# A change to a kernel

A Trainium2 kernel in raw Bass. Each change is traced through the code before it is run; then its result is given, and at the end why.

## The inputs

From the reference program:

~~~python
D_MODEL = 1024
BATCH = 1
SEQ = 512
DEPTH = 2
RG_WIDTH = D_MODEL // 2
RG_BLOCKS = 8
RG_BLOCK = RG_WIDTH // RG_BLOCKS
CONV_WIDTH = 4
RG_C = 8.0
GLA_HEADS = 4
GLA_VDIM = D_MODEL // 2
GLA_KDIM = GLA_VDIM // 2
GLA_HK = GLA_KDIM // GLA_HEADS
GLA_HV = GLA_VDIM // GLA_HEADS
GLA_LOWRANK = 16
GLA_GATE_TAU = 16.0
GLA_CHUNK = 64
EVEN_IN = 2 * RG_WIDTH + 2 * GLA_KDIM + 2 * GLA_VDIM + GLA_LOWRANK
MIX_WIDTH = RG_WIDTH + GLA_VDIM
FOX_HEADS = 16
FOX_HD = D_MODEL // FOX_HEADS
FOX_BLOCK = 128
ODD_IN = 4 * D_MODEL + FOX_HEADS
D_FF = 4 * D_MODEL
N_EVEN = (DEPTH + 1) // 2
N_ODD = DEPTH // 2
ALPHA = (2 * DEPTH) ** 0.25
BETA = (8 * DEPTH) ** -0.25
LN_EPS = 1e-5
RMS_EPS = 1e-6
HEAD_DIM = 64
ATTN_SCALE = HEAD_DIM ** -0.5
ROPE_THETA = 10000.0
Q_BLOCK = 128
NEG_INF = -1e30
NORM_EPS = 1e-6
A_HEADS = D_MODEL // (4 * HEAD_DIM)
A_KV_HEADS = max(1, A_HEADS // 2)
A_WINDOW = 128
B_HEADS = D_MODEL // (4 * HEAD_DIM)
B_KV_HEADS = 1
CMP_STRIDE = 16
SLC_LEN = 64
def setup_inputs(seed=0):
    out = dict(first_inputs(seed))
    for name, value in second_inputs(seed + 1).items():
        if name != "x":
            out[name + "_2"] = value
    return out
def setup_inputs(seed=0):
    import zlib
    import numpy as np
    out = dict(_drawn_inputs(seed))
    spreads = {}
    factors = {'ev_conv_b': 3.51,
     'ev_rg_ba': 54.325,
     'ev_rg_bx': 37.568,
     'ev_gla_w_up': 3.088,
     'ev_gla_b_up': 8.0,
     'ev_gla_norm_g': 6.621,
     'od_b_f': 37.488,
     'od_q_norm_g': 8.0,
     'od_k_norm_g': 8.0,
     'mlp_b1': 3.945,
     'mlp_b2': 2.772,
     'ada_b_2': 3.769,
     'attn_sinks_2': 8.0,
     'cmp_k_w1_2': 4.316,
     'cmp_k_w2_2': 4.387,
     'cmp_pe_k_2': 8.0,
     'cmp_pe_v_2': 8.0,
     'gdn_norm_2': 2.7}
    for name, (base, spread) in spreads.items():
        noise = np.random.default_rng([zlib.crc32(name.encode()), seed]).standard_normal(out[name].shape)
        drawn = base * np.exp(spread * noise) if base else spread * noise
        out[name] = jnp.asarray(drawn.astype(out[name].dtype))
    for name, factor in factors.items():
        out[name] = (out[name] * factor).astype(out[name].dtype)
    return out
~~~

## The kernel

This version passes the check below. Parts that the changes do not touch are left out, as marked.

~~~python
import collections
import numpy as np
import concourse.bass as bass
from concourse import mybir
from concourse.alu_op_type import AluOpType as ALU
P = 128
D = 1024
T = 512
KT = D // P
NTB = T // P
RING = 4
NSPLIT = 3
# ... lines 13 to 20 left out
GLA_CH = 64
# ... lines 22 to 27 left out
HALF = 16
# ... lines 29 to 35 left out
        self.at, self.n = {}, 0
# ... lines 37 to 39 left out
CONST = Columns([("ident", 128), ("ones", 128), ("mean", 128), ("mean4", 128), ("one64", 128), ("mean64", 128), ("tri", 128),
# ... lines 41 to 51 left out
    def put(name, a, rows=P):
# ... lines 53 to 123 left out
        for n, key in enumerate(keys):
# ... lines 125 to 133 left out
        for half in range(2):
# ... lines 135 to 150 left out
    for half in range(2):
# ... lines 152 to 181 left out
    for key in panel_keys():
# ... lines 183 to 186 left out
    first = np.stack([[panels_of(np.asarray(i[name][l])) for name in ("cmp_k_w1_2", "cmp_v_w1_2")] for l in range(L2)])
# ... lines 188 to 201 left out
    rows = lambda v: np.broadcast_to(v[None, :], (P, v.shape[0]))
# ... lines 203 to 211 left out
        for i, key in enumerate(panels):
# ... lines 213 to 217 left out
        for half in range(2):
# ... lines 219 to 242 left out
    for hp in range(KT):
# ... lines 244 to 256 left out
    def step(self, name, by=1):
        sem = self.sem(name)
        self.value[name] += by
        return sem, by
    def mark(self, name, *event, by=1):
        sem = self.sem(name)
        self.value[name] += by
        self.also(name, *event)
        return sem, by
    def also(self, name, *event):
        assert event not in self.made, event
        self.made[event] = (name, self.value[name])
    def last(self, name):
        return self.sem(name), self.value[name]
    def at(self, *event):
        if not self.table:
            return self.sem("unknown"), 1
        name, value = self.table[event]
        return self.sem(name), value
def build(nc, io, table):
    ev = Ledger(nc, table)
    at, mark, step, last = ev.at, ev.mark, ev.step, ev.last
    v, s, g, pe, sp = nc.vector, nc.scalar, nc.gpsimd, nc.tensor, nc.sync
    B = [nc.alloc_psum_tensor(f"bank{k}", [P, 512], F32) for k in range(8)]
    KEYS = panel_keys()
    PANELS = {}
    for n, key in enumerate(KEYS):
# ... lines 284 to 290 left out
    UHI = sb_alias("in_high", nc.sbuf_base, [P, KT, T], F32R)
    ULO = sb("in_low", [P, KT, T], F32R)
    U2 = sb_alias("work_2", nc.sbuf_base, [P, KT, T], F32)
    M = sb("mixer_out", [P, KT, T])
    H = sb("hidden", [P, 32, T])
    HSPLIT = sb_alias("hidden_split", nc.sbuf_base, [P, 2, HALF, T], F32R)
# ... lines 297 to 307 left out
    COL = sb("columns", [P, 256])
    PB = sb("probs", [P, 3, T])
    PT = sb("probs_T", [P, 2, T])
    TMP = sb("tmp", [P, 2, T + 3])
    def const(name, rows=P):
        c, w = CONST.at[name]
        return C[0:rows, c:c + w]
    def vec1(name, a=0, b=None, rows=P):
        c, w = VEC1.at[name]
        return V1[0:rows, c + a:c + (w if b is None else b)]
# ... lines 318 to 321 left out
    ident, ones = const("ident"), const("ones")
# ... lines 323 to 328 left out
    blk = lambda b: slice(b * P, b * P + P)
    chunk = lambda c: slice(c * 64, c * 64 + 64)
    r4 = lambda ap: ap.rearrange("p (b c) -> p b c", b=NTB)
    over = lambda ap: ap.rearrange("p (a c) -> p a c", a=1).broadcast_to([P, 2 * NTB, 64])
    r8 = lambda ap: ap.rearrange("p (n c) -> p n c", n=2 * NTB)
    half = lambda z: slice(64 * z, 64 * z + 64)
    wide = lambda a, n=4: H[:, a:a + n, :].rearrange("p a t -> p (a t)")
    u = lambda k: U[:, k, :]
    mix = lambda k: M[:, k, :]
    u_split = lambda k: (UHI[:, k, :], ULO[:, k, :])
    h_split = lambda k: (HSPLIT[:, 0, k, :], HSPLIT[:, 1, k, :])
# ... lines 340 to 346 left out
    def ahead(key):
        turn = split_turn[PANELS[key][-1]]
        i = turn + NSPLIT - 1
        for l in range(L2):
            if turn < hyb_turn(l):
                i = min(i, hyb_turn(l))
# ... lines 353 to 360 stand in the diff
    PBC = PB[:, :, :].rearrange("p a t -> p (a t)")
    conv_tile = lambda m: TMP[:, m, :] if m < 2 else PBC[:, (m - 2) * (T + 3):(m - 1) * (T + 3)]
    rg_bank = lambda m: (B[2], B[3], B[0], B[1])[m]
    LS = COL[:, 64:68]
    ket = H[:, KET:KET + 2, :].rearrange("p (b x) t -> p b (x t)", b=1)[:, 0, :].rearrange("p (b k) -> p b k", b=NTB)
    vt = H[:, VT:VT + 4, :]
    att = [H[:, XR + z, :] for z in range(2)]
# ... lines 368 to 420 left out
    def fox_items():
        items = []
        for hp in range(KT):
            q, k_ = (fox_tile(hp, z) for z in (0, 1))
# ... lines 425 to 433 left out
    def hyb_items(l):
        items = []
        add, mul, c0 = const("cmp_add"), const("cmp_mul"), CONST.at["band"][0]
        for hp in range(2):
            for b in range(NTB):
                lo = max(0, b - 1)
# ... lines 440 to 447 left out
        for hp in range(2):
# ... lines 449 to 468 left out
        for pair in range(2):
# ... lines 470 to 491 left out
    def hidden_ready(event, n, k, a=0):
        return (*event, a + n - 2) if k == 0 else (*event, a + n - 1) if k == n - 1 else None
    def tensor_program():
# ... lines 495 to 520 left out
        def gemm(key, x, ktiles=KT, ready=None, idle=0):
            bank = gemm_bank(key)
            busy(bank, idle)
            k = 0
            for n in PANELS[key]:
                z = split_turn[n] % NSPLIT
                pe.wait_ge(*at("low", n))
                for j in range(min(KT, ktiles - k)):
                    if ready is not None and ready(k) is not None:
                        pe.wait_ge(*at(*ready(k)))
                    cols = slice(j * P, j * P + P)
                    high, low = x(k)
                    pe.matmul(bank[:, :], WHI[:, z, cols], high, start=(k == 0), stop=False)
                    pe.matmul(bank[:, :], WHI[:, z, cols], low, start=False, stop=False)
                    ins = pe.matmul(bank[:, :], WLO[:, z, cols], high, start=False, stop=(k == ktiles - 1))
                    k += 1
                ins.then_inc(*mark("panels_used", "used", n))
            ev.also("panels_used", "gemm", key)
        def gemm_some(key, a, b, ready=None):
# ... lines 540 to 544 left out
            for j in range(a, b):
# ... lines 546 to 548 left out
                high, low = u_split(j)
# ... lines 550 to 556 left out
        def gemm_pair(keys, x, ready, between=lambda k: None, idle=5):
# ... lines 558 to 562 left out
            for k in range(KT + 2):
                between(k)
                for bank, n, j in zip(banks, used, (k, k - 2)):
# ... lines 566 to 570 left out
                    high, low = x(j)
# ... lines 572 to 577 left out
        def gemm_tok(name, panels, per, width, event, banks, between=lambda i: None):
# ... lines 579 to 610 left out
        def mean_of_sums(bank, event, total, tiles, ready):
            pe.wait_ge(*at("partial", *event))
            pe.matmul(bank[:, :], const("mean"), total, start=True, stop=False, skip_group_check=True)
            for z in range(2):
                pe.wait_ge(*at(*ready(KT - 2 + z)))
# ... lines 616 to 620 left out
        def ln_shift(i):
            pe.wait_ge(*at("ln_sum4", i))
            ins = pe.matmul(B[2][:, :], const("mean4"), LN_SUM, start=True, stop=True)
# ... lines 624 to 628 left out
        def layer_norm(i):
            pe.wait_ge(*at("ln_part", i))
            pe.matmul(B[2][:, :], const("mean"), LN_SUM, start=True, stop=False, skip_group_check=True)
            pe.wait_ge(*at("res", i, KT - 1))
            ins = pe.matmul(B[2][:, :], const("mean"), X[:, KT - 1, :], start=False, stop=True, skip_group_check=True)
            ins.then_inc(*mark("tensor_means", "ln_mean", i))
            pe.wait_ge(*at("ln_added", i, KT - 2))
            pe.matmul(B[3][:, :], const("mean"), LN_SQUARES, start=True, stop=False, skip_group_check=True)
# ... lines 637 to 648 stand in the diff
                mean_of_sums(B[2], ("ln_mean", i), M[:, 0, :], (X[:, KT - 2, :], X[:, KT - 1, :]), lambda k: ("res", i, k))
        def mlp(l, i):
            for half in range(2):
                if half == 0:
                    gemm_pair([("up", l, 0, 0), ("up", l, 0, 1)], u_split, lambda k: ("norm_out", "ln", i - 1, k),
                              idle=10 if i == 3 else 5)
                for j in range(2 if half == 0 else 0, HALF):
                    gemm(("up", l, half, j), u_split)
                for m in range(KT):
                    gemm(("down", l, half, m), h_split, HALF, ready=lambda k: hidden_ready(("up_low", l, half), HALF, k) if m == 0 else None)
                    if half and m == 4:
                        ln_shift(i)
        def even():
            gemm_eight()
            gemm(("zl",), u_split)
# ... lines 664 to 708 stand in the diff
                    hp, ho = h // 2, 64 * (h % 2)
                    col = kv_col(c, hp)
# ... lines 711 to 718 stand in the diff
                banks = gla_banks(hp)
                for e in range(2):
                    h = 2 * hp + e
                    for b in range(NTB):
                        for y in range(2):
                            for z in range(2):
                                o = 64 * z
                                pe.matmul(banks[z][half(y), e * 256 + b * 64:e * 256 + b * 64 + 64],
                                          vt[o:o + 64, b, h * P + 64 * y:h * P + 64 * y + 64],
                                          att[e][o:o + 64, b * P + hp * 64:b * P + hp * 64 + 64], start=True, stop=True)
                for c in range(8):
                    for y in range(2):
# ... lines 731 to 743 stand in the diff
                ins = pe.matmul(B[2 + h][:, :], ones, H[:, RT + h, :], start=True, stop=True)
                ins.then_inc(*mark("tensor_even", "gla_norm", h))
        def paired_attention(name, items, probs, turn_banks, slots, begin, fill, out_free):
            n = len(items) // 2
            for d in range(slots):
# ... lines 749 to 761 left out
                if 2 <= d <= n + 1:
                    out_free(d - 2)
                    pair = [(items[i], PT[0:min(P, items[i]["width"]), i % 2, :]) for i in (2 * d - 4, 2 * d - 3)]
# ... lines 765 to 940 left out
        def delta_step(l, name, *which):
# ... lines 942 to 1052 left out
            elif name == "decayed":
# ... lines 1054 to 1056 left out
                for h in range(GH):
                    for z in range(2):
                        pe.matmul(scan_o(h)[half(z), :], state[c % 2][:, h, half(z)], H[:, h, chunk(c)], start=(h < 2),
                                  stop=False, skip_group_check=True)
            elif name == "kv":
# ... lines 1062 to 1065 left out
                if c < 7:
                    for h, w, y in pairs:
                        ins = pe.matmul(scan_kv(h)[half(y), :], H[half(w), KDEC + h, chunk(2 * b + y)], VN[half(w), h // 2, :],
                                        start=True, stop=True)
                    ins.then_inc(*mark("tensor_gdn", "scan_kv", l, c))
                for h, w, y in pairs:
                    ins = pe.matmul(scan_o(h)[half(y), :], VN[half(w), h // 2, half(y)],
# ... lines 1073 to 1081 stand in the diff
        fox()
        project(lambda m: ("fox_out", m), 2, lambda k: ("fox_low", k))
        layer_norm(2)
# ... lines 1085 to 1092 left out
    def vector_program():
        prepared = 0
        def low(n):
            z = split_turn[n] % NSPLIT
            v.wait_ge(*at("high", n))
            v.tensor_tensor(WLO[:, z, :], ring[:, n % RING, :], WHI[:, z, :].bitcast(F32),
                            ALU.subtract).then_inc(*mark("weights_low", "low", n))
        def modulation(n, col):
            w = ring[:, n % RING, :]
            v.wait_ge(landed[n % RING], 16 * (n // RING + 1))
            if col in (0, 96):
                v.wait_ge(*at("silu_c", col // 96))
            v.tensor_tensor_reduce(w, w, SC[:, :], 1.0, vec1("ada_b", col, col + 1), ALU.mult, ALU.add,
                                   MODS[:, col:col + 1]).then_inc(*mark("modulations", "ada", col))
        def prepare(upto):
            nonlocal prepared
            while prepared < upto:
                n = prepared
                prepared += 1
                if KEYS[n][0] == "ada":
                    modulation(n, KEYS[n][1])
                elif n in split_turn:
                    low(n)
        def softplus_neg(sem, out, x, tmp, event):
            v.wait_ge(*at("softplus", event))
            v.tensor_scalar(out, x, 0.0, None, ALU.min).then_inc(*step(sem))
            v.wait_ge(*last(sem))
            v.tensor_tensor(out, tmp, out, ALU.subtract).then_inc(*mark(sem, "softplus_neg", event))
            v.wait_ge(*last(sem))
        def conv4(sem, src, tile, wcol, bias, event):
# ... lines 1123 to 1217 left out
        def norm_split(event, gain, shift, root, ready=None):
# ... lines 1219 to 1234 left out
        def input_low(k, src, high, event):
            v.wait_ge(*at(*high))
            v.tensor_tensor(ULO[:, k, :], src, UHI[:, k, :].bitcast(F32), ALU.subtract).then_inc(
                *mark("vector_norm", *event))
# ... lines 1239 to 1274 left out
        def project(key, i, mod):
            for m in range(KT):
                if i == 0:
                    residual(key(m), i, m, ("res", i, m))
                    partial_sum("residual", M[:, 0, :], lambda k: X[:, k, :], m, ("ln_mean", i))
                    continue
                if m == KT - 1:
                    ln_add(i, 6)
                if m < 5:
                    residual(key(m), i, m, ("res", i, m))
                else:
                    prepare(ahead(key(m)))
                    v.wait_ge(*at("evicted", key(m)))
                    v.wait_ge(*at("ln_pre", i, m))
                    v.tensor_tensor(X[:, m, :], X[:, m, :], TMP[:, m % 2, 0:T], ALU.add).then_inc(
                        *mark("residual", "res", i, m))
                ln_sum4(i, m)
                ln_shift(i, m, ALPHA)
                ln_adds(i, m)
        def even():
            sem = "vector_even"
            v.memset(TMP[:, :, 0:3], 0.0).then_inc(*step(sem))
            for m in (2, 3):
                v.memset(conv_tile(m)[:, 0:3], 0.0).then_inc(*(mark(sem, "conv_edge") if m == 3 else step(sem)))
            softplus_neg(sem, LS, vec1("rg_lam"), COL[:, 68:72], "rg_lam")
            v.tensor_scalar(LS, LS, -8.0, None, ALU.mult).then_inc(*mark(sem, "rg_log"))
            prepare(ahead(("first", KT - 1)))
            for m in range(4):
                if m:
                    prepare(ahead((("zl",), ("v", 0), ("v", 1))[m - 1]))
# ... lines 1305 to 1353 stand in the diff
            for z in range(2):
                v.copy_predicated(att[z].rearrange("p (n t) -> p n t", n=8), mask8,
                                  B[4 + z][:, :].rearrange("p (n t) -> p n t", n=8)).then_inc(*step(sem))
            v.wait_ge(*at("gla_kv"))
            v.memset(ST[:, 0, :, :], 0.0).then_inc(*step(sem))
            for c in range(7):
                v.wait_ge(*last(sem))
                for hp in range(2):
                    col = kv_col(c, hp)
                    ins = v.scalar_tensor_tensor(ST[:, c + 1, hp, :], ST[:, c, hp, :],
# ... lines 1364 to 1398 stand in the diff
                c = 8 * (d % 4)
                if d < n:
                    for z in range(2):
                        i = 2 * d + z
                        it, w = items[i], items[i]["width"]
                        bias(i)
# ... lines 1405 to 1407 left out
                        v.tensor_tensor_reduce(probs[i % 4][:, 0:w], B[2 + z][:, 0:w], it["mask"], -1.0, it.get("least", 3.0e38),
                                               ALU.add, ALU.min, COL[:, c + z:c + z + 1]).then_inc(*mark(sem, *name, "max", i))
                fill(d, 0)
                if d < n:
                    it, tot = items[2 * d], COL[:, c + 2:c + 4]
                    if it.get("sink") is not None:
                        v.wait_ge(*at(*name, "sink", 2 * d + 1))
                        v.tensor_tensor(tot, tot, COL[:, c + 4:c + 6], ALU.add).then_inc(*step(sem))
# ... lines 1416 to 1424 left out
                    for z in range(1 if scalar_scales(name, it) else 2):
                        i, t1 = 2 * d + z, COL[:, c + 2 + z:c + 3 + z]
                        it, p = items[i], probs[i % 4][:, 0:items[i]["width"]]
                        if it.get("valid") is not None:
                            v.scalar_tensor_tensor(p, p, t1, it["valid"], ALU.mult, ALU.mult).then_inc(
                                *mark(sem, *name, "probs", i))
                        else:
                            v.tensor_scalar(p, p, t1, None, ALU.mult).then_inc(*mark(sem, *name, "probs", i))
                fill(d, 1)
                if 1 <= d <= n:
                    i = 2 * d - 1
                    w, bank = items[i]["width"], turn_banks[i % len(turn_banks)]
                    rows, cols = min(P, w), P * -(-w // P)
                    v.wait_ge(*at(*name, "turns", i))
                    v.tensor_copy(PT[0:rows, 1, 0:cols], bank[0:rows, 0:cols]).then_inc(*mark(sem, *name, "turned", i))
                if d >= 2:
                    end(d - 2)
        def fox():
# ... lines 1443 to 1462 left out
            def bias(i):
# ... lines 1464 to 1778 left out
    def scalar_program():
# ... lines 1780 to 1786 left out
        def prepare(upto):
            nonlocal prepared
            while prepared < upto:
                n = prepared
                prepared += 1
                if n in split_turn:
                    high(n)
        def evict(key, dst, func=ACT.Copy, view=lambda z: z, **kw):
            prepare(ahead(key))
            s.wait_ge(*at("gemm", key))
            s.activation(dst, view(B_of(key)[:, :]), func, **kw).then_inc(*mark("scalar_evict", "evicted", key))
# ... lines 1798 to 1802 left out
        def input_high(k, src, ready, event):
            s.wait_ge(*at(*ready))
            s.activation(UHI[:, k, :], src, ACT.Copy).then_inc(*mark("scalar_norm", *event))
        def exp_ln_tables():
            s.add_instruction(mybir.InstLoadActFuncSet(name=nc.get_next_instruction_name(), ins=[], outs=[],
                                                       act_func_set_id=EXP_LN))
        def softplus(sem, x, tmp, event):
            s.activation(tmp, x, ACT.Abs).then_inc(*step(sem))
            s.wait_ge(*last(sem))
            s.activation(tmp, tmp, ACT.Exp, scale=-1.0).then_inc(*step(sem))
            s.wait_ge(*last(sem))
            s.activation(tmp, tmp, ACT.Ln, bias=1.0).then_inc(*mark(sem, "softplus", event))
        def inv_sqrt(sem, bank, eps, out, event, scale=1.0, key=None):
            s.activation(out, bank[:, :], ACT.Ln, bias=EPS[eps], scale=scale).then_inc(
                *(step(sem) if key is None else mark(sem, "evicted", key)))
# ... lines 1818 to 1831 left out
        def project(key, i, mod, bias):
            s.wait_ge(*at("ada", 24 * i + 23))
            for m in range(KT):
                if i and m == KT - 1:
                    ln_square(i, 6)
                residual(key(m), m, mod[:, 16:24], bias, ("res", i, m - 2) if m > 1 else None)
                if i and m == 5:
                    for k in range(5):
                        ln_square(i, k)
                if i and m == 6:
                    ln_square(i, 5)
# ... lines 1843 to 1870 left out
        def norm_high(event, shift):
            for k in range(KT):
                s.wait_ge(*at("norm_scaled", *event, k))
                s.activation(UHI[:, k, :], H[:, STAGE + k, :], ACT.Identity, bias=shift[:, k:k + 1]).then_inc(
# ... lines 1875 to 1880 left out
        def hidden_high(at_, tmp, event):
            s.activation(HSPLIT[:, 0, at_, :], tmp, ACT.Copy).then_inc(*mark("scalar_mlp", *event))
# ... lines 1883 to 1902 left out
        def even():
            sem = "scalar_even"
            softplus(sem, vec1("rg_lam"), COL[:, 68:72], "rg_lam")
            prepare(ahead(("first", KT - 1)))
            s.wait_ge(*at("xr_sum"))
            s.wait_ge(*at("conv_edge"))
            for m in range(4):
                s.activation(conv_tile(m)[:, 3:3 + T], B[4 + m][:, :], ACT.Copy).then_inc(
                    *mark("scalar_evict", "evicted", ("xr", m)))
            for key, tile, scale in ((("q", 0), Q, 0.125), (("q", 1), Q + 1, 0.125), (("k", 0), K_, 1.0), (("k", 1), K_ + 1, 1.0)):
                s.wait_ge(*at("gemm", key))
# ... lines 1914 to 1971 stand in the diff
                    dst = H[:, OG[2 * hp + e], :].rearrange("p (b o t) -> p b o t", o=2, t=64)
                    for o in range(2):
                        ins = s.activation(dst[:, :, o, :], r4(gla_banks(hp)[o][:, e * 256:e * 256 + 256]), ACT.Copy)
                        ins.then_inc(*(mark(sem, "gla_intra", hp, e) if o else step(sem)))
# ... lines 1976 to 1999 stand in the diff
                c = 8 * (d % 4)
                early = name[0] == "hyb" and STEPS.get((d, 0), ("",))[0] in ("xt", "p", "uw")
                if early:
                    fill(d, 0)
                if d < n:
                    for z in range(2):
# ... lines 2006 to 2008 left out
                        s.activation(p, p, ACT.Exp, bias=nm, scale=-1.0, accum_out=COL[:, c + 2 + z:c + 3 + z]).then_inc(
                            *mark(sem, *name, "exp", i))
                        if items[i].get("sink") is not None:
                            s.activation(COL[:, c + 4 + z:c + 5 + z], items[i]["sink"], ACT.Exp, bias=nm).then_inc(
# ... lines 2013 to 2015 left out
                if 1 <= d <= n:
                    i = 2 * d - 2
                    w, bank = items[i]["width"], turn_banks[i % len(turn_banks)]
                    rows, cols = min(P, w), P * -(-w // P)
                    s.wait_ge(*at(*name, "turns", i))
                    s.activation(PT[0:rows, 0, 0:cols], bank[0:rows, 0:cols], ACT.Copy).then_inc(*mark(sem, *name, "turned", i))
                if d < n and scalar_scales(name, items[2 * d + 1]):
# ... lines 2023 to 2025 left out
                    s.activation(p, p, ACT.Copy, scale=COL[:, c + 3:c + 4]).then_inc(*mark(sem, *name, "probs", i))
# ... lines 2027 to 2029 left out
        def fox():
# ... lines 2031 to 2034 left out
            s.wait_ge(*at("evicted", ("fl",)))
            softplus(sem, z, tmp, "fl")
# ... lines 2037 to 2042 left out
            def root(hp, z):
                s.wait_ge(*at("fox_mean", hp, z))
                if z:
                    s.wait_ge(*at("fox_q", hp))
                elif hp:
                    s.wait_ge(*at("fox_k", hp - 1))
                inv_sqrt(sem, B_of(("fnorm", hp, z)), 1e-6, H[:, 9, :], ("fox_rms", hp, z), key=("fnorm", hp, z))
            def gate(hp):
                gt = fox_tile(hp, 2)
                if hp > 1:
                    s.wait_ge(*at("fox_mix", hp - 2))
                evict(("fg", hp), gt, ACT.Exp, scale=-1.0)
                s.wait_ge(*at("evicted", ("fg", hp)))
                s.activation(gt, gt, ACT.Ln, bias=1.0).then_inc(*step(sem))
                s.wait_ge(*last(sem))
                s.activation(gt, gt, ACT.Exp, scale=-1.0).then_inc(*mark(sem, "fox_gate", hp))
# ... lines 2059 to 2088 left out
        def hybrid(l):
# ... lines 2090 to 2093 left out
            def rope(key, scale, before):
# ... lines 2095 to 2099 left out
                for q in range(4):
                    src = q ^ 1
                    ins = s.activation(rope_rot(key)[32 * q:32 * q + 32, :], B_of(key)[32 * src:32 * src + 32, :], ACT.Copy,
                                       scale=scale if q % 2 else -scale)
# ... lines 2104 to 2359 left out
        for n, key in enumerate(KEYS):
# ... lines 2361 to 2384 left out
    first, second = compression_weights(i)
# ... lines 2386 to 2408 left out
~~~

## The check

Each version is built for the chip and then run in the instruction-level simulator with its race detector on. The run must end, and the outputs must be finite and agree with the reference within bounds. A version can fail by a data race, a semaphore race, a deadlock, NaN or inf, wrong values, a read of memory that it has not written, or a refusal by the build. The simulator fills memory that was never written with NaN and refuses most reads of bytes that still belong to an earlier tile. The race detector takes semaphore waits and drains, with what follows from them, as order. Queue order serves between TensorE's matmuls and transposes, except in the row-tile case below; on another engine it does not order a compute instruction's write after an earlier compute instruction's read, whatever the distance. It also counts as data races, when nothing orders them, two engines on one PSUM bank and 32-partition quadrant, reads included; two matmuls from different row tiles of one tiling mode into one bank and quadrant; and two Pool instructions in which different Q7 cores both read or both write the same 16 partitions, the cores being counted from each operand's start partition. A wait on an engine's compute instruction covers its earlier compute instructions. Most reads of SBUF or PSUM bytes last written under another tensor's name are refused, padding included.

## Change 1, to the kernel above

~~~diff
--- before.py
+++ after.py
@@ -353,8 +353,13 @@
         return split_panels[min(i, len(split_panels) - 1)] + 1
     XR, YR, Q, K_, GG, VT = 0, 4, 8, 10, 12, 16
     RT, IT, AT_ = 20, 24, 28
-    EB, QD, KD, KE, T1, KET = 20, 22, 24, 26, 28, 30
-    OG = [Q, Q + 1, K_, K_ + 1]
+    KET, EB = 12, 14
+    OG = [K_, K_ + 1, Q, Q + 1]
+    gla_x = lambda m: TMP[:, m, 0:T]
+    gla_cum = lambda m: M[:, 6 + m, :]
+    gla_t = lambda m: M[:, 4 + m, :]
+    MIX_LO = (2, 3, 0, 1)
+    even_split = lambda k: (HSPLIT[:, 0, YR + k, :], HSPLIT[:, 0, MIX_LO[k], :]) if k < 4 else u_split(k)
     vtok = lambda hp, c, hr: H[:, 12 + 2 * c + hp // 4, (hp % 4) * P + hr.start:(hp % 4) * P + hr.stop]
     ZL = PT[0:16, 0, :]
     RGM = H[:, 12:14, :].rearrange("p a t -> p (a t)").rearrange("p (m c) -> p m c", m=8)
@@ -637,12 +642,12 @@
             pe.wait_ge(*at("ln_square", i, KT - 1))
             ins = pe.matmul(B[3][:, :], const("mean"), LN_LAST, start=False, stop=True, skip_group_check=True)
             ins.then_inc(*mark("tensor_means", "ln_var", i))
-        def project(key, i, ready, first=0):
+        def project(key, i, ready, first=0, x=u_split):
             for m in range(first, KT):
                 if key(m) == ("fox_out", 0):
                     gemm_some(key(m), 3, KT, ready)
                 else:
-                    gemm(key(m), u_split, ready=ready if m == 0 else None)
+                    gemm(key(m), x, ready=ready if m == 0 else None)
                 if i and m == 4:
                     ln_shift(i)
             if i == 0:
@@ -664,45 +669,40 @@
             def gates(i):
                 if i == 0:
                     pe.wait_ge(*at("evicted", ("xr", 3)))
-                if i < 2:
-                    return
-                for m in range(4):
-                    if i == 2:
-                        pe.wait_ge(*at("xr_conv", m))
-                        pe.wait_ge(*at("evicted", (("q", 0), ("q", 1), ("k", 1), ("zl",))[m]))
-                        pe.wait_ge(*at("rg_landed"))
-                    else:
-                        pe.wait_ge(*at("rg_gate", 0, m))
-                    pe.matmul(rg_bank(m)[:, :], RGM[:, 4 * (i - 2) + m, :], H[:, XR + m, :], start=True, stop=True).then_inc(
-                        *mark("tensor_even", "rg_sum", i - 2, m))
+                elif i == 1:
+                    for m in range(2):
+                        pe.wait_ge(*at("evicted", ("q", m)))
+                        pe.wait_ge(*at("evicted", ("zl",)))
+                        ins = pe.matmul(B[2 + m][:, :], vec1("gla_up", m * P, m * P + P, rows=16), ZL, start=True, stop=True)
+                        ins.then_inc(*mark("tensor_even", "gla_logits", m))
+                else:
+                    for m in range(4):
+                        if i == 2:
+                            pe.wait_ge(*at("xr_conv", m))
+                            pe.wait_ge(*at(*(("gla_u", 0), ("gla_u", 1), ("evicted", ("k", 1)), ("evicted", ("zl",)))[m]))
+                            pe.wait_ge(*at("rg_landed"))
+                        else:
+                            pe.wait_ge(*at("rg_gate", 0, m))
+                        pe.matmul(rg_bank(m)[:, :], RGM[:, 4 * (i - 2) + m, :], H[:, XR + m, :], start=True, stop=True).then_inc(
+                            *mark("tensor_even", "rg_sum", i - 2, m))
             gemm_tok(("v",), 4, 2, 512, ("v",), B[4:8], gates)
+            pe.wait_ge(*at("loads"))
             for m in range(2):
-                pe.wait_ge(*at("rg_gate", 1, 3))
-                pe.wait_ge(*at("evicted", ("zl",)))
-                ins = pe.matmul(B[2 + m][:, :], vec1("gla_up", m * P, m * P + P, rows=16), ZL, start=True, stop=True)
-                ins.then_inc(*mark("tensor_even", "gla_logits", m))
-                gemm(("yr", m), u_split)
-            gemm(("yr", 2), u_split)
-            gemm(("yr", 3), u_split)
-            for m in range(2):
+                pe.wait_ge(*at("rg_gate", 1, 3 * m))
                 pe.wait_ge(*at("gla_ke", m))
-                pe.wait_ge(*at("loads"))
-                if m == 0:
-                    pe.wait_ge(*at("v_out", NTB - 1))
                 for b in range(NTB):
-                    ins = pe.transpose(B[4 + m][:, blk(b)], H[:, KE + m, blk(b)], ident)
+                    ins = pe.transpose(B[2 + m][:, blk(b)], H[:, K_ + m, blk(b)], ident)
                 ins.then_inc(*mark("tensor_even", "ke_turned", m))
-            gemm(("gg", 0), u_split)
+            gemm(("yr", 0), u_split)
+            pe.wait_ge(*at("v_out", NTB - 1))
             pe.wait_ge(*at("ket", 1))
-            pe.wait_ge(*at("att_zero"))
             for h in range(4):
                 hp, ho = h // 2, 64 * (h % 2)
                 for c in range(8):
                     o, col = 64 * (c % 2), (c // 2) * P + hp * 64
-                    ins = pe.matmul(B[4 + h % 2][o:o + 64, col:col + 64], H[ho:ho + 64, KD + hp, chunk(c)],
-                                    H[ho:ho + 64, QD + hp, chunk(c)], start=True, stop=True)
+                    ins = pe.matmul(B[4 + h % 2][o:o + 64, col:col + 64], gla_x(hp)[ho:ho + 64, chunk(c)],
+                                    H[ho:ho + 64, Q + hp, chunk(c)], start=True, stop=True)
             ins.then_inc(*mark("tensor_even", "gla_att"))
-            pe.wait_ge(*at("gla_u", 1))
             for c in range(8):
                 o, b = 64 * (c % 2), c // 2
                 for h in range(4):
@@ -711,8 +711,8 @@
                     ins = pe.matmul(kv_bank(c)[ho:ho + 64, col:col + P], ket[o:o + 64, b, h * 64:h * 64 + 64],
                                     vt[o:o + 64, b, h * P:h * P + P], start=True, stop=True)
             ins.then_inc(*mark("tensor_even", "gla_kv"))
-            gemm(("gg", 1), u_split)
-            gemm(("gg", 2), u_split)
+            for m in range(1, 4):
+                gemm(("yr", m), u_split)
             def gla_out(hp):
                 if hp:
                     pe.wait_ge(*at("gla_intra", 0, 1))
@@ -731,13 +731,17 @@
                         for e in range(2):
                             ho = 64 * e
                             ins = pe.matmul(banks[2 + e][half(y), chunk(c)], ST[ho:ho + 64, c, hp, half(y)],
-                                            H[ho:ho + 64, QD + hp, chunk(c)], start=True, stop=True)
+                                            H[ho:ho + 64, Q + hp, chunk(c)], start=True, stop=True)
                 ins.then_inc(*mark("tensor_even", "gla_out", hp))
             pe.wait_ge(*at("gla_state"))
             gla_out(0)
+            gemm(("gg", 0), u_split)
+            gla_out(1)
+            gemm(("gg", 1), u_split)
+            gla_norm(0)
+            gemm(("gg", 2), u_split)
+            gla_norm(1)
             gemm(("gg", 3), u_split)
-            gla_out(1)
-            gla_norm(0)
         def gla_norm(hp):
             pe.wait_ge(*at("gla_square", hp))
             for h in (2 * hp, 2 * hp + 1):
@@ -1073,9 +1077,8 @@
                                     qk(l, h)[half(w), 64 * b:64 * b + 64], start=False, stop=True, skip_group_check=True)
                 ins.then_inc(*mark("tensor_gdn", "scan_o", l, c))
         even()
-        gemm_pair([("even_out", 0), ("even_out", 1)], u_split, lambda k: ("even_low", k),
-                  lambda k: gla_norm(1) if k == 3 else None)
-        project(lambda m: ("even_out", m), 0, None, 2)
+        gemm_pair([("even_out", 0), ("even_out", 1)], even_split, lambda k: ("even_low", k), idle=0)
+        project(lambda m: ("even_out", m), 0, None, 2, even_split)
         plain_norm(0)
         mlp(0, 1)
         layer_norm(1)
@@ -1305,49 +1308,52 @@
                 v.wait_ge(*at("evicted", ("xr", m)))
                 conv4(sem, conv_tile(m), H[:, XR + m, :], lambda j: vec1("conv_w", 4 * j + m, 4 * j + m + 1),
                       vec1("conv_b", m, m + 1), ("xr_conv", m))
+            for m in range(2):
+                softplus_neg(sem, gla_x(m), gla_x(m), gla_cum(m), ("gla", m))
+            for m in range(2):
+                v.tensor_scalar(gla_x(m), gla_x(m), -1.0 / 16.0, None, ALU.mult).then_inc(*step(sem))
+                v.wait_ge(*last(sem))
+                v.tensor_tensor_scan(gla_cum(m), const("chunk_reset"), gla_x(m), 0.0, ALU.mult, ALU.add).then_inc(
+                    *mark(sem, "gla_cum", m))
+            prepare(ahead(("v", 2)))
+            for m in range(2):
+                qd, k_, kd, bc, eb, t1 = H[:, Q + m, :], H[:, K_ + m, :], gla_x(m), gla_cum(m), H[:, EB + m, :], gla_t(m)
+                v.wait_ge(*at("gla_exp", m))
+                v.tensor_tensor(qd, qd, eb, ALU.mult).then_inc(*step(sem))
+                v.tensor_tensor(kd, k_, t1, ALU.mult).then_inc(*step(sem))
+                bc3 = bc.rearrange("p (c t) -> p c t", t=GLA_CH)
+                t3 = t1.rearrange("p (c t) -> p c t", t=GLA_CH)
+                v.wait_ge(*last(sem))
+                v.tensor_tensor(t3, bc3[:, :, GLA_CH - 1:GLA_CH].broadcast_to([P, 8, GLA_CH]), bc3,
+                                ALU.subtract).then_inc(*mark(sem, "gla_end", m))
+            for m in range(2):
+                k_ = H[:, K_ + m, :]
+                v.wait_ge(*at("gla_end_exp", m))
+                v.tensor_tensor(k_, k_, gla_t(m), ALU.mult).then_inc(*mark(sem, "gla_ke", m))
+            prepare(ahead(("v", 3)))
             r, i_, a, xr, yr = wide(RT), wide(IT), wide(AT_), wide(XR), wide(YR)
             th = M[:, 4:8, :].rearrange("p a t -> p (a t)")
             rgo = M[:, 0:4, :].rearrange("p a t -> p (a t)")
             v.wait_ge(*at("rg_gate", 1, 3))
             v.tensor_tensor(i_, i_, xr, ALU.mult).then_inc(*step(sem))
-            prepare(ahead(("v", 2)))
             v.wait_ge(*at("rg_decay"))
-            v.tensor_tensor(rgo, a, a, ALU.mult).then_inc(*step(sem))
+            v.wait_ge(*last(sem))
+            v.tensor_tensor(xr, a, a, ALU.mult).then_inc(*step(sem))
             v.wait_ge(*at("rg_tanh"))
             v.wait_ge(*last(sem))
-            v.scalar_tensor_tensor(th, rgo, 1.0, th, ALU.add, ALU.mult).then_inc(*mark(sem, "rg_ratio"))
-            prepare(ahead(("v", 3)))
+            v.scalar_tensor_tensor(r, xr, 1.0, r, ALU.add, ALU.mult).then_inc(*mark(sem, "rg_ratio"))
+            prepare(ahead(("yr", 0)))
+            v.wait_ge(*at("rg_ratio"))
+            v.memset(H[:, XR:XR + 2, :], 0.0).then_inc(*step(sem))
             v.wait_ge(*at("rg_sqrt"))
-            v.tensor_tensor(i_, i_, th, ALU.mult).then_inc(*mark(sem, "rg_in"))
+            v.tensor_tensor(i_, i_, r, ALU.mult).then_inc(*mark(sem, "rg_in"))
             v.wait_ge(*last(sem))
             for m in range(4):
+                if m == 2:
+                    prepare(ahead(("yr", 1)))
                 v.tensor_tensor_scan(M[:, m, :], H[:, AT_ + m, :], H[:, IT + m, :], 0.0, ALU.mult, ALU.add).then_inc(
                     *mark(sem, "rg_scan", m))
-            for m in range(2):
-                softplus_neg(sem, H[:, KD + m, :], H[:, QD + m, :], H[:, KE + m, :], ("gla", m))
-                prepare(ahead(("yr", m)))
-            for m in range(2):
-                la, bc = H[:, KD + m, :], H[:, KE + m, :]
-                v.tensor_scalar(la, la, -1.0 / 16.0, None, ALU.mult).then_inc(*step(sem))
-                v.wait_ge(*last(sem))
-                v.tensor_tensor_scan(bc, const("chunk_reset"), la, 0.0, ALU.mult, ALU.add).then_inc(
-                    *mark(sem, "gla_cum", m))
-            for m in range(2):
-                qd, kd, bc, eb, t1 = (H[:, z + m, :] for z in (QD, KD, KE, EB, T1))
-                prepare(ahead(("yr", 2)))
-                v.wait_ge(*at("gla_exp", m))
-                v.tensor_tensor(qd, H[:, Q + m, :], eb, ALU.mult).then_inc(*step(sem))
-                v.tensor_tensor(kd, H[:, K_ + m, :], t1, ALU.mult).then_inc(*step(sem))
-                bc3 = bc.rearrange("p (c t) -> p c t", t=GLA_CH)
-                t3 = t1.rearrange("p (c t) -> p c t", t=GLA_CH)
-                v.wait_ge(*last(sem))
-                v.tensor_tensor(t3, bc3[:, :, GLA_CH - 1:GLA_CH].broadcast_to([P, 8, GLA_CH]), bc3,
-                                ALU.subtract).then_inc(*mark(sem, "gla_end", m))
-                v.wait_ge(*at("gla_end_exp", m))
-                v.tensor_tensor(bc, H[:, K_ + m, :], t1, ALU.mult).then_inc(*mark(sem, "gla_ke", m))
-            prepare(ahead(("gg", 0)))
-            v.memset(H[:, XR:XR + 2, :], 0.0).then_inc(*mark(sem, "att_zero"))
-            prepare(ahead(("gg", 1)))
+            prepare(ahead(("yr", 2)))
             mask8 = const("gla_mask").bitcast(I32).rearrange("p (a t) -> p a t", a=1).broadcast_to([P, 8, 64])
             v.wait_ge(*at("gla_att"))
             v.wait_ge(*last(sem))
@@ -1364,35 +1370,50 @@
                                                  H[:, EB + hp, c * 64 + 63:c * 64 + 64], kv_bank(c)[:, col:col + P],
                                                  ALU.mult, ALU.add)
                     ins.then_inc(*(mark(sem, "gla_state") if (c, hp) == (6, 1) else step(sem)))
+            prepare(ahead(("yr", 3)))
             v.wait_ge(*at("yr_square"))
             v.tensor_scalar(th, th, 0.044715, 1.0, ALU.mult, ALU.add).then_inc(*step(sem))
             v.wait_ge(*last(sem))
             v.tensor_tensor(th, th, yr, ALU.mult).then_inc(*mark(sem, "yr_poly"))
-            v.wait_ge(*at("yr_tanh"))
-            v.scalar_tensor_tensor(th, th, 1.0, yr, ALU.add, ALU.mult).then_inc(*step(sem))
-            v.wait_ge(*last(sem))
-            v.scalar_tensor_tensor(rgo, th, 0.5, rgo, ALU.mult, ALU.mult).then_inc(*mark(sem, "rg_mix"))
+            prepare(ahead(("gg", 0)))
             def gla_sum(hp):
                 for e in range(2):
                     o = H[:, OG[2 * hp + e], :]
                     v.wait_ge(*at("gla_intra", hp, e))
                     v.tensor_tensor(o, o, gla_banks(hp)[2 + e][:, :], ALU.add).then_inc(
                         *mark(sem, "gla_sum", hp, e))
-            gla_sum(0)
-            prepare(ahead(("gg", 3)))
-            for k in range(4):
-                input_low(k, M[:, k, :], ("even_high", k), ("even_low", k))
-            gla_sum(1)
-            for h in range(4):
+            def mix_low(k):
+                high, lo = even_split(k)
+                v.wait_ge(*at("even_high", k))
+                v.tensor_tensor(lo, M[:, k, :], high.bitcast(F32), ALU.subtract).then_inc(*mark(sem, "even_low", k))
+            def gla_mix(h):
                 v.wait_ge(*at("gla_rms", h))
                 o = H[:, OG[h], :]
                 v.scalar_tensor_tensor(o, o, vec1("gla_g", h, h + 1), H[:, IT + h, :], ALU.mult, ALU.mult).then_inc(
                     *step(sem))
+                v.wait_ge(*at("evicted", ("gg", h)))
                 v.wait_ge(*last(sem))
                 v.tensor_tensor(M[:, 4 + h, :], o, H[:, GG + h, :], ALU.mult).then_inc(*mark(sem, "gla_mix", h))
-                if h:
-                    input_low(3 + h, M[:, 3 + h, :], ("even_high", 3 + h), ("even_low", 3 + h))
-            input_low(7, M[:, 7, :], ("even_high", 7), ("even_low", 7))
+            gla_sum(0)
+            v.wait_ge(*at("yr_tanh"))
+            v.scalar_tensor_tensor(th, th, 1.0, yr, ALU.add, ALU.mult).then_inc(*step(sem))
+            v.wait_ge(*last(sem))
+            v.scalar_tensor_tensor(rgo, th, 0.5, rgo, ALU.mult, ALU.mult).then_inc(*mark(sem, "rg_mix"))
+            prepare(ahead(("gg", 1)))
+            mix_low(0)
+            mix_low(1)
+            gla_sum(1)
+            mix_low(2)
+            mix_low(3)
+            prepare(ahead(("gg", 2)))
+            gla_mix(0)
+            gla_mix(1)
+            gla_mix(2)
+            prepare(ahead(("gg", 3)))
+            mix_low(4)
+            gla_mix(3)
+            for h in range(1, 4):
+                mix_low(4 + h)
         def paired_attention(name, items, probs, turn_banks, slots, bias, fill, end):
             n, sem = len(items) // 2, "vector_attention"
             for d in range(slots):
@@ -1914,58 +1935,51 @@
                 s.activation(H[:, tile, :], B_of(key)[:, :], ACT.Copy, scale=scale).then_inc(
                     *mark("scalar_evict", "evicted", key))
             evict(("zl",), ZL, view=lambda z: z[0:16, :])
+            s.wait_ge(*at("loads"))
+            s.wait_ge(*at("xr_conv", 1))
             prepare(ahead(("v", 1)))
-            for half in range(2):
+            for m in range(2):
+                s.wait_ge(*at("gla_logits", m))
+                s.activation(gla_x(m), B[2 + m][:, :], ACT.Identity, bias=vec1("gla_b", m, m + 1)).then_inc(*mark(sem, "gla_u", m))
+            for m in range(2):
+                s.wait_ge(*at("gla_u", m))
+                softplus(sem, gla_x(m), gla_cum(m), ("gla", m))
+            def gate(half):
                 for m in range(4):
                     s.wait_ge(*at("rg_sum", half, m))
                     s.activation(H[:, (RT, IT)[half] + m, :], rg_bank(m)[:, :], ACT.Sigmoid,
                                  bias=vec1(("rg_ba", "rg_bx")[half], m, m + 1)).then_inc(*mark(sem, "rg_gate", half, m))
+            gate(0)
+            prepare(ahead(("v", 2)))
+            for m in range(2):
+                s.wait_ge(*at("gla_cum", m))
+                s.activation(H[:, EB + m, :], gla_cum(m), ACT.Exp).then_inc(*step(sem))
+                s.activation(gla_t(m), gla_cum(m), ACT.Exp, scale=-1.0).then_inc(*mark(sem, "gla_exp", m))
+            for m in range(2):
+                s.wait_ge(*at("gla_end", m))
+                s.activation(gla_t(m), gla_t(m), ACT.Exp).then_inc(*mark(sem, "gla_end_exp", m))
+            prepare(ahead(("v", 3)))
+            gate(1)
             s.wait_ge(*at("rg_log"))
-            s.wait_ge(*at("rg_gate", 0, 3))
             for m in range(4):
                 ins = s.activation(H[:, AT_ + m, :], H[:, RT + m, :], ACT.Exp, scale=LS[:, m:m + 1])
                 ins.then_inc(*(mark(sem, "rg_decay") if m == 3 else step(sem)))
-            prepare(ahead(("v", 2)))
             for m in range(4):
-                ins = s.activation(M[:, 4 + m, :], H[:, RT + m, :], ACT.Tanh, scale=LS[:, m:m + 1])
+                ins = s.activation(H[:, RT + m, :], H[:, RT + m, :], ACT.Tanh, scale=LS[:, m:m + 1])
                 ins.then_inc(*(mark(sem, "rg_tanh") if m == 3 else step(sem)))
-            prepare(ahead(("v", 3)))
-            th = M[:, 4:8, :].rearrange("p a t -> p (a t)")
-            s.wait_ge(*at("rg_ratio"))
-            s.activation(th, th, ACT.Sqrt, scale=-1.0).then_inc(*mark(sem, "rg_sqrt"))
             evict_blocks(("v",), ("v", 3), B[4:8], lambda b: vt[:, b, :], 512, ("v_out",))
-            exp_ln_tables()
-            s.wait_ge(*at("loads"))
-            for m in range(2):
-                x = H[:, QD + m, :]
-                s.wait_ge(*at("gla_logits", m))
-                s.wait_ge(*at("rg_scan", 3))
-                s.activation(x, B[2 + m][:, :], ACT.Identity, bias=vec1("gla_b", m, m + 1)).then_inc(*mark(sem, "gla_u", m))
-                s.wait_ge(*last(sem))
-                softplus(sem, x, H[:, KE + m, :], ("gla", m))
-                evict(("yr", m), H[:, YR + m, :])
-            for m in range(2):
-                s.wait_ge(*at("gla_cum", m))
-                s.activation(H[:, EB + m, :], H[:, KE + m, :], ACT.Exp).then_inc(*step(sem))
-                s.activation(H[:, T1 + m, :], H[:, KE + m, :], ACT.Exp, scale=-1.0).then_inc(*mark(sem, "gla_exp", m))
-            evict(("yr", 2), H[:, YR + 2, :])
-            for m in range(2):
-                if m:
-                    evict(("yr", 3), H[:, YR + 3, :])
-                s.wait_ge(*at("gla_end", m))
-                s.activation(H[:, T1 + m, :], H[:, T1 + m, :], ACT.Exp).then_inc(*mark(sem, "gla_end_exp", m))
-            prepare(ahead(("gg", 0)))
             for m in range(2):
                 s.wait_ge(*at("ke_turned", m))
-                s.activation(ket[:, :, m * P:m * P + P], r4(B[4 + m][:, :]), ACT.Copy).then_inc(*mark(sem, "ket", m))
-            evict(("gg", 0), H[:, GG, :], ACT.Silu)
+                s.activation(ket[:, :, m * P:m * P + P], r4(B[2 + m][:, :]), ACT.Copy).then_inc(*mark(sem, "ket", m))
+            prepare(ahead(("yr", 0)))
+            s.wait_ge(*at("rg_ratio"))
+            s.activation(wide(RT), wide(RT), ACT.Sqrt, scale=-1.0).then_inc(*mark(sem, "rg_sqrt"))
+            for m in range(4):
+                evict(("yr", m), H[:, YR + m, :])
+            th = M[:, 4:8, :].rearrange("p a t -> p (a t)")
+            s.wait_ge(*at("gla_ke", 1))
             s.wait_ge(*at("evicted", ("yr", 3)))
-            s.wait_ge(*at("rg_in"))
             s.activation(th, wide(YR), ACT.Square).then_inc(*mark(sem, "yr_square"))
-            evict(("gg", 1), H[:, GG + 1, :], ACT.Silu)
-            evict(("gg", 2), H[:, GG + 2, :], ACT.Silu)
-            s.wait_ge(*at("yr_poly"))
-            s.activation(th, th, ACT.Tanh, scale=float(np.sqrt(2.0 / np.pi))).then_inc(*mark(sem, "yr_tanh"))
             def intra(hp):
                 s.wait_ge(*at("gla_out", hp))
                 for e in range(2):
@@ -1976,24 +1990,35 @@
             def square(hp):
                 pair = lambda z: H[:, z + 2 * hp:z + 2 * hp + 2, :].rearrange("p a t -> p (a t)")
                 s.wait_ge(*at("gla_sum", hp, 1))
-                s.activation(pair(RT), pair(Q), ACT.Square).then_inc(*mark(sem, "gla_square", hp))
+                og = H[:, OG[2 * hp]:OG[2 * hp] + 2, :].rearrange("p a t -> p (a t)")
+                s.activation(pair(RT), og, ACT.Square).then_inc(*mark(sem, "gla_square", hp))
             def root(h):
                 s.wait_ge(*at("gla_norm", h))
                 inv_sqrt(sem, B[2 + h], 1e-6, H[:, IT + h, :], ("gla_rms", h), scale=1.0 / P)
+            def mix_high(k, event):
+                s.wait_ge(*at(*event))
+                s.activation(even_split(k)[0], M[:, k, :], ACT.Copy).then_inc(*mark("scalar_norm", "even_high", k))
             intra(0)
+            s.wait_ge(*at("yr_poly"))
+            s.activation(th, th, ACT.Tanh, scale=float(np.sqrt(2.0 / np.pi))).then_inc(*mark(sem, "yr_tanh"))
             square(0)
+            evict(("gg", 0), H[:, GG, :], ACT.Silu)
+            mix_high(0, ("rg_mix",))
+            mix_high(1, ("rg_mix",))
+            intra(1)
+            mix_high(2, ("rg_mix",))
+            mix_high(3, ("rg_mix",))
+            s.wait_ge(*at("gla_state"))
+            evict(("gg", 1), H[:, GG + 1, :], ACT.Silu)
+            square(1)
+            exp_ln_tables()
+            for h in range(4):
+                root(h)
+            evict(("gg", 2), H[:, GG + 2, :], ACT.Silu)
             evict(("gg", 3), H[:, GG + 3, :], ACT.Silu)
-            for k in range(4):
-                input_high(k, M[:, k, :], ("rg_mix",), ("even_high", k))
+            for h in range(4):
+                mix_high(4 + h, ("gla_mix", h))
             exp_ln_tables()
-            intra(1)
-            root(0)
-            square(1)
-            root(1)
-            for h in range(4):
-                input_high(4 + h, M[:, 4 + h, :], ("gla_mix", h), ("even_high", 4 + h))
-                if h < 2:
-                    root(2 + h)
         def paired_attention(name, items, probs, turn_banks, slots, fill, end):
             n, sem = len(items) // 2, "scalar_attention"
             for d in range(slots):
~~~

### Trace

1. What each hunk alters.
- Names: KET moves to H tiles 12-13 and EB to 14-15. OG is reordered. `gla_x` is TMP, `gla_cum` is M[6:8], `gla_t` is M[4:6]. `even_split` uses HSPLIT tiles YR+k and MIX_LO[k].
- `project` takes `x`.
- PE `gates`: `gla_logits` goes into B[2], B[3] at i == 1. The transposes move to B[2+m]. att reads `gla_x` and Q. The yr and gg gemms and the norms are reordered.
- `gemm_pair` and `project` read `even_split`.
- Vector `even`: the GLA gate work moves before the RG work, `xr` holds a*a, `r` holds the ratio, and `mix_low` and `gla_mix` are new.
- Scalar `even`: `gla_u` and softplus come early, `gate(half)` is split, Tanh is written in place in RT, Sqrt runs on RT, and `mix_high` is new.

2. Names and aliases. Is HSPLIT the same memory as H? Its definition follows H with the same 32 tiles, and `sb_alias` itself is not printed. If it is H, the highs fall on tiles 4-7 and the lows on tiles 2, 3, 0, 1. `mix_high` and `mix_low` write under the "hidden_split" name, and the gemm reads that name. Tiles 0 and 1 hold `att` until `gla_out(1)`. `mix_low(2)` and `mix_low(3)` follow `gla_sum(1)`, whose wait `at("gla_intra", 1, e)` comes after `gla_out(1)`. This closes.

3. PE banks at `gates(1)`. B[2] and B[3] wait for `evicted q0` and `evicted q1`. At i == 2, rg_bank(0) = B[2] waits `("gla_u", 0)`, and B[3] waits `("gla_u", 1)`. B[0] and B[1] keep the k1 and zl waits. The transposes write B[2] after `rg_gate(1, 0)` and B[3] after `rg_gate(1, 3)`, which covers `rg_gate(1, 1)`. The kv matmuls lost `gla_u 1`, but `at("ket", 1)` covers the reads of B[2] and B[3], and `v_out` covers B[4:8]. The gla_up operand is read before PE's "loads" wait. The old matmul also preceded that wait, although it stood behind `rg_gate(1, 3)`. The lines that load V1 are left out, so nothing is decided there.

4. TMP and M. `gla_x(0)` and `gla_x(1)` overwrite conv tiles 0 and 1. Scalar waits `xr_conv 1` first, which covers the vector's earlier conv reads. Softplus writes M[6+m], and `softplus_neg` waits for it and ends with `v.wait_ge(*last(sem))`. The cumulative scan can therefore overwrite M[6+m] after its last reader. The `kd` write to `gla_x(m)` follows the scan's read through `gla_cum` and then `gla_exp`. `t3` follows `v.wait_ge(*last(sem))`.

5. Tiles 12-15. RGM (12, 13) is read until `rg_sum(1, 3)`, which scalar has awaited in `gate(1)` before it writes `ket`. EB (14, 15) is outside RGM. gg0 and gg1 overwrite ket after the kv matmuls, because their gemms are later on PE. gg2 goes into tile 14, after `s.wait_ge(*at("gla_state"))`. This closes.

6. Waits removed on scalar. The old code had `s.wait_ge(*at("rg_gate", 0, 3))` before the decay Exp, which reads RT. Is the read of RT still ordered after its write? `gate(1)` waits `rg_sum(1, m)`. PE issued that only after `rg_gate(0, m)`, for m = 0..3. So RT is complete before Exp reads it.

7. The new in-place Tanh. Scalar issues, for m = 0..3, `ins = s.activation(H[:, AT_ + m, :], H[:, RT + m, :], ACT.Exp, scale=LS[:, m:m + 1])`. It then issues, for m = 0..3, `ins = s.activation(H[:, RT + m, :], H[:, RT + m, :], ACT.Tanh, scale=LS[:, m:m + 1])`.
- m = 0: Exp reads tile 20 and Tanh writes tile 20, three instructions apart.
- m = 2: Exp reads tile 22 and Tanh writes tile 22.
- m = 3: Exp reads tile 23 and marks `rg_decay`; Tanh 3 writes tile 23.
Is there a wait between the two loops? The first loop ends with `ins.then_inc(*(mark(sem, "rg_decay") if m == 3 else step(sem)))`, and the next line opens the second loop. There is no `wait_ge`, drain or prepare call between them; the old `prepare(ahead(("v", 2)))` at that place is gone.

8. Does anything else order them? The Exp loop's increments on "scalar_even" are awaited by vector only (`rg_decay`), and scalar takes nothing back from vector between the two loops. The engine's queue is strict FIFO, but the check states that queue order outside TensorE does not order a write after an earlier read, whatever the distance. The old Tanh wrote `M[:, 4 + m, :]`, so this read and write did not meet before. Tile 20 is thus read by Exp and written by Tanh with nothing between them. All four tiles, 20 to 23, are affected on every schedule.

9. Same pattern on vector. `i_ *= xr` is followed by a write of `xr`, with `v.wait_ge(*last(sem))` between them. The memset of XR:XR+2 waits `rg_ratio`, which covers the read of `xr`. Scalar's Sqrt on RT waits `rg_ratio` too. Scalar's Square over M[4:8] waits `gla_ke 1`, after every reader of `gla_t` and `gla_cum`. These places are ordered.

10. Panels and deadlock. Keys run v0-3, yr0-3, gg0-3, as before, and each `prepare(ahead(key))` makes the panel two turns ahead. Vector's `ahead(("yr", 2))` needs the high of gg0. Scalar makes that in `evict(("yr", 2))` after yr1 is used, and PE reaches yr1 after att and kv, which do not wait for that vector step. Vector's `ahead(("gg", 1))` needs the high of gg3. Scalar makes it after `intra(1)`, which depends on `gla_intra(0, 1)` and PE. Vector's `ahead(("gg", 2))` needs the roots, which need `gla_sum(1)`, already issued. No cycle shows.

11. Tail. `gla_norm(1)` writes B[4] and B[5] after `gla_square(1)`, so after `gla_sum(1)`. `gla_mix` waits for `evicted gg h`. `rg_mix` comes before the highs overwrite yr. Gemm bank choice is unprinted; the norms' waits cover the gla banks.

12. Weighing. The values look right, since in practice Tanh trails Exp. The only certain fault is the unordered write of H[RT + m] by Tanh after the read by Exp on ScalarE. It does not depend on the schedule and it comes before the even mixer's output. The unseen V1 load is only a possibility, and it would also be a data race. The forecast is a data race reported on the hidden tensor at tiles 20 to 23.

Verdict before the run: it fails with a data race (chance of passing: 6 in 100).

### Result

The version deadlocked.

~~~text
DeadlockException: Deadlock detected!
simulate(): machine quiescent with 26 timeline(s) still parked — deadlock:
  core 0 I-16000: parked on SemWait { wait: SyncWait { sync_type: semaphore, id: 140, ant_name: Some("weights_high"), wait_mode: sem_ge_imm, wait_value: Some(20), wait_reg: None }, receive_overhead_ns: 7 }
  core 0 I-21092: parked on SemWait { wait: SyncWait { sync_type: semaphore, id: 109, ant_name: Some("vector_even"), wait_mode: sem_ge_imm, wait_value: Some(68), wait_reg: None }, receive_overhead_ns: 8 }
  core 0 I-24932: parked on SemWait { wait: SyncWait { sync_type: semaphore, id: 121, ant_name: Some("vector_fox"), wait_mode: sem_ge_imm, wait_value: Some(3), wait_reg: None }, receive_overhead_ns: 8 }
[cut]
~~~

## Trying a fix

The first line is likely VectorE's: weights_high 20 is the high of gg2, counting eight first panels, zl, v0-3, yr0-3, gg0-2. The change put `prepare(ahead(("gg", 0)))` before `gla_sum(0)`. ScalarE makes that high in `evict(("gg", 0)...)`, after `square(0)`. Its wait for `gla_sum` 0, 1 is the second line: with four increments per left-out `conv4`, vector_even reaches 66 at `yr_poly` and 68 there. Each engine waits for the other; step 10 missed it. The vector_fox 3 wait likely follows. VectorE can issue `gla_sum(0)` first; moving its prepare keeps ScalarE's order. The later printed prepares do not cross this way. Separately, a wait on `rg_decay` is added between the Exp reads and the Tanh write of step 7.

~~~diff
--- before.py
+++ after.py
@@ -1376,5 +1376,4 @@
             v.wait_ge(*last(sem))
             v.tensor_tensor(th, th, yr, ALU.mult).then_inc(*mark(sem, "yr_poly"))
-            prepare(ahead(("gg", 0)))
             def gla_sum(hp):
                 for e in range(2):
@@ -1396,4 +1395,5 @@
                 v.tensor_tensor(M[:, 4 + h, :], o, H[:, GG + h, :], ALU.mult).then_inc(*mark(sem, "gla_mix", h))
             gla_sum(0)
+            prepare(ahead(("gg", 0)))
             v.wait_ge(*at("yr_tanh"))
             v.scalar_tensor_tensor(th, th, 1.0, yr, ALU.add, ALU.mult).then_inc(*step(sem))
@@ -1965,4 +1965,5 @@
                 ins = s.activation(H[:, AT_ + m, :], H[:, RT + m, :], ACT.Exp, scale=LS[:, m:m + 1])
                 ins.then_inc(*(mark(sem, "rg_decay") if m == 3 else step(sem)))
+            s.wait_ge(*at("rg_decay"))
             for m in range(4):
                 ins = s.activation(H[:, RT + m, :], H[:, RT + m, :], ACT.Tanh, scale=LS[:, m:m + 1])
~~~

`gla_sum(0)` needs only `gla_intra`, so ScalarE passes `square(0)` and makes the high of gg2 that VectorE then awaits. Highs of gg3 and the first two even_out panels follow waits that VectorE has already served. The added wait names earlier ScalarE work and closes no cycle. No increment is added, so counts stay. The remaining risk is a race or cycle in the left-out bank handover, which the deadlock may have hidden. Chance of passing: 77 in 100.

The patched version passed the check.

The pass confirms the cycle's cure: moving the prepare lets `gla_sum(0)` run first, and the patched version was not run on a chip. The rest of the change's reordering stays. The wait on `rg_decay` adds order between Exp and Tanh. The count at `gla_sum` rests on a guess of four increments per left-out `conv4`, and the reading of weights_high 20 as gg2 rests on a panel order whose lines are left out. The printed code shows no other place to mend.

## Why change 1 failed

A wait for a panel's high must not stand before an increment that the producer of that high awaits first; this follows from in-order issue. Before the change, ScalarE ran `prepare(ahead(("gg", 0)))` ahead of its `ke_turned` waits, and VectorE issued `gla_sum(0)` before its gg3 prepare. The Trainium skill's hang guide lists unsatisfiable semaphore waits as a cause of hangs. A chip would therefore hang too (not run).

The trace in hindsight. Step 10 went wrong. It tested "Vector's `ahead(("yr", 2))`", then `("gg", 1)` and `("gg", 2)`, skipped `("gg", 0)`, and concluded "No cycle shows." Listing the waits that ScalarE meets before `evict(("gg", 0), ...)` beside what VectorE has issued by then would have shown the cycle.

Steps 7, 8 and 12 forecast a data race of Tanh over RT after Exp, "on every schedule". The deadlocked run had likely passed both loops, since `yr_poly` stands behind them, and its printed message names no race. The check's stated rule on queue order supports the forecast, but no run bears it out. The patched version adds a wait there, so its pass cannot tell whether that wait was needed.

Step 12 also said "The only certain fault" was that race, with the deadlock already dismissed.

To carry over. When work is reordered on two engines, one of which makes the weight highs that the other awaits, pair every `prepare` on the consumer with the producer's matching one, and list each wait the producer meets before reaching it. None of those waits may need an increment that the consumer issues only after its own `prepare`. An `evict` that prepares implicitly counts as such a point, and skipping one pair can miss the cycle.
